# A change to a kernel

A Trainium2 kernel in Tile for eight cores. Each change is traced through the code before it is run; then its result is given, and at the end why.

## The inputs

From the reference program:

~~~python
D_MODEL = 1024
BATCH = 1
SEQ = 512
DEPTH = 1
CHUNK = 64
EPS = 1e-6
A_HEADS = 8
A_KV_HEADS = 2
A_HEAD_DIM = 64
A_GROUP = A_HEADS // A_KV_HEADS
A_WINDOW = 128
A_WINDOW_CHUNKS = A_WINDOW // CHUNK
REL_BUCKETS = 32
REL_MAX_DIST = 128
B_HEADS = 4
B_KEY_DIM = 128
B_VAL_DIM = 128
B_CONV = 4
B_CONV_CH = 2 * B_HEADS * B_KEY_DIM + B_HEADS * B_VAL_DIM
MEM_LEN = 256
X_HEADS = 4
X_HEAD_DIM = 128
N_GROUPS = 4
EXPERTS_PER_GROUP = 8
N_EXPERTS = N_GROUPS * EXPERTS_PER_GROUP
TOP_K_IN_GROUP = 2
D_EXPERT = 256
IN_SIZES = (A_HEADS * A_HEAD_DIM, A_KV_HEADS * A_HEAD_DIM, A_KV_HEADS * A_HEAD_DIM,
            B_HEADS * B_KEY_DIM, B_HEADS * B_KEY_DIM, B_HEADS * B_VAL_DIM, B_HEADS * B_VAL_DIM,
            B_HEADS, B_HEADS, D_MODEL, D_MODEL)
IN_COLS = sum(IN_SIZES)
kernel_name = "hybrid_swa_gdn_hmoe_block"
~~~

The reference program's inputs, by name, type and shape, before any split over the cores:

~~~text
x: bfloat16 [1, 512, 1024]
mem: bfloat16 [1, 256, 1024]
rel_bias_table: bfloat16 [32, 8]
norm_mix_g: bfloat16 [1, 1024]
w_in: bfloat16 [1, 1024, 4872]
a_sink: bfloat16 [1, 8]
b_conv_w: bfloat16 [1, 4, 1536]
b_A_log: bfloat16 [1, 4]
b_dt_bias: bfloat16 [1, 4]
b_norm_g: bfloat16 [1, 128]
w_up_a: bfloat16 [1, 512, 1024]
w_up_b: bfloat16 [1, 512, 1024]
w_out: bfloat16 [1, 1024, 1024]
norm_x_g: bfloat16 [1, 1024]
norm_mem_g: bfloat16 [1, 1024]
w_cq: bfloat16 [1, 1024, 512]
w_ck: bfloat16 [1, 1024, 512]
w_cv: bfloat16 [1, 1024, 512]
w_co: bfloat16 [1, 512, 1024]
norm_ffn_g: bfloat16 [1, 1024]
w_group_router: bfloat16 [1, 1024, 4]
b_group_router: bfloat16 [1, 4]
w_expert_router: bfloat16 [1, 1024, 32]
b_expert_router: bfloat16 [1, 32]
w_exp_gate: bfloat16 [1, 32, 1024, 256]
w_exp_up: bfloat16 [1, 32, 1024, 256]
w_exp_down: bfloat16 [1, 32, 256, 1024]
norm_final_g: bfloat16 [1024]
~~~

## The kernel

This version passes the check below. Parts that the changes do not touch are left out, as marked.

~~~python
import numpy as np
import ml_dtypes
import concourse.bass as bass
from concourse import mybir
BF = mybir.dt.bfloat16
F32 = mybir.dt.float32
AF = mybir.ActivationFunctionType
ALU = mybir.AluOpType
AX = mybir.AxisListType
ALLC = ("core_a", "core_b", "hbm")
GROUPS = [list(range(8))]
NEG = -30000.0
def input_shard_spec():
    return {
        "rel_bias_table": (None, ALLC),
        "a_sink": (None, ALLC),
        "b_A_log": (None, ("core_a", "core_b")),
        "b_dt_bias": (None, ("core_a", "core_b")),
        "w_ck": (None, None, ALLC),
        "w_cv": (None, None, ALLC),
        "w_exp_gate": (None, ALLC, None, None),
        "w_exp_up": (None, ALLC, None, None),
        "w_exp_down": (None, ALLC, None, None),
    }
_THR = [1, 2, 3, 4, 5, 6, 7, 8, 12, 16, 23, 32, 46, 64, 91]
def _bucket(rel):
    n = abs(rel)
    return (16 if rel > 0 else 0) + sum(n >= t for t in _THR)
def _consts():
    i = np.arange(128)
    r, c = i[:, None], i[None, :]
    same = (r // 64) == (c // 64)
    mats = {}
    mats["ident"] = np.eye(128)
    mats["ones"] = np.ones((128, 128))
    mats["U1"] = same & (r <= c)
    mats["SEL"] = same & (r > c)
    ch = np.zeros((128, 2))
    ch[:64, 0] = 1
    ch[64:, 1] = 1
    mats["CH"] = ch
    mats["MS"] = np.where(same & (r > c), 0.0, NEG)
    mats["MIT"] = np.where(same & (r <= c), 0.0, NEG)
    mats["D16"] = (r // 16) == (c // 16)
    mats["B32T"] = ((r // 32) == (c // 32)) & (r // 16 % 2 == 0) & (c // 16 % 2 == 1)
    mats["B64T"] = same & (r // 32 % 2 == 0) & (c // 32 % 2 == 1)
    mats["J"] = np.eye(128)[::-1]
    q = 127 - r
    j = np.arange(256)[None, :]
    kc = (j - 128) // 64
    qc = q // 64
    valid = (kc == qc) | (kc == qc - 1)
    mats["MR"] = np.where(valid, 0.0, NEG)
    oh = np.zeros((128, 384))
    for t in range(383):
        oh[_bucket(t - 255), t] = 1.0
    mats["OH"] = oh
    mats["FOLD"] = (r % 64) == (c % 64)
    mats["TRI"] = (r % 64) < (c % 64)
    mats["IOTA"] = np.tile(np.arange(1, 65)[None, :], (128, 1))
    offs, cols, o = {}, [], 0
    for k, m in mats.items():
        m = np.asarray(m, dtype=np.float32)
        offs[k] = (o, m.shape[1])
        cols.append(m)
        o += m.shape[1]
    return np.concatenate(cols, axis=1).astype(ml_dtypes.bfloat16), offs
def kernel(tc, ins, outs):
    import contextlib
    nc = tc.nc
    V, S, T, P, Y = nc.vector, nc.scalar, nc.tensor, nc.gpsimd, nc.sync
    out = outs[0]
    cnp, coff = _consts()
    cdram = nc.inline_tensor(cnp, name="k_consts")
    pid = nc.sync.partition_id()
    ppid = nc.gpsimd.partition_id()
    ds = bass.ds
    with contextlib.ExitStack() as st:
        pool = st.enter_context(tc.sbuf_pool(name="main", bufs=1))
        work = st.enter_context(tc.sbuf_pool(name="work", bufs=2))
        psum = st.enter_context(tc.psum_pool(name="ps", bufs=4))
        dram = st.enter_context(tc.tile_pool(name="dr", bufs=1, space=bass.MemoryType.DRAM))
        mst = st.enter_context(contextlib.ExitStack())
        cur = [mst.enter_context(tc.sbuf_pool(name="mix", bufs=1))]
        lvp = mst.enter_context(tc.sbuf_pool(name="lvp", bufs=12))
        tmp = mst.enter_context(tc.sbuf_pool(name="tmp", bufs=3))
        SH = {"x0": "s0", "AT": "s0", "x1": "s1", "GLI": "s1", "x2t": "s2", "R": "s2", "x3t": "s3", "kdz": "s3"}
        def tl(shape, dt=BF, name=None):
            return cur[0].tile(shape, dt, name=name, **({"tag": SH[name]} if name in SH else {}))
        def pl(shape, dt=BF, name=None, tag=None):
            return pool.tile(shape, dt, name=name, **({"tag": tag} if tag else {}))
        cnt = [0]
        def ps(shape=(128, 512), dt=F32, tag="a"):
            cnt[0] += 1
            return psum.tile(list(shape), dt, name=f"ps{cnt[0]}", tag=tag, bufs={"a": 4, "b": 2, "c": 2}[tag])
        def bc(ap, shape):
            return ap.to_broadcast(shape)
        x = ins["x"][0]
        xt = [tl([128, 1024], name=n) for n in ("x0", "x1", "x2t", "x3t")]
        cst = pl([128, cnp.shape[1]], name="cst")
        n1 = coff["MS"][0]
        rows = pl([64, 128], name="rows")
        V.memset(rows[:], 0.0)
        Y.dma_start(out=xt[0][:], in_=x[0:128, :])
        S.dma_start(out=cst[:, 0:n1], in_=cdram[:, 0:n1])
        for t in range(1, 4):
            Y.dma_start(out=xt[t][:], in_=x[t * 128:(t + 1) * 128, :])
        P.dma_start(out=rows[0:8, :], in_=ins["norm_mix_g"][0, :].rearrange("(a b) -> a b", b=128))
        phb = ppid // 2
        cw_ = ins["b_conv_w"][0]
        for j in range(3):
            P.dma_start(out=rows[40 + 4 * j:44 + 4 * j, :], in_=cw_[:, ds(phb * 128 + 512 * j, 128)])
        scl = tl([128, 4], name="scl")
        P.dma_start(out=scl[:, 1:2], in_=ins["b_A_log"][0, :].partition_broadcast(128))
        P.dma_start(out=scl[:, 2:3], in_=ins["b_dt_bias"][0, :].partition_broadcast(128))
        S.dma_start(out=cst[:, n1:], in_=cdram[:, n1:])
        def C(n, lo=0, hi=None):
            o, w = coff[n]
            hi = w if hi is None else hi
            return cst[:, o + lo:o + hi]
        ident = C("ident")
        hb = pid // 2
        win = ins["w_in"][0].rearrange("(k p) n -> p k n", p=128)
        wtm = tl([128, 8, 66], name="wtm")
        wk = tl([128, 8, 128], name="wk")
        wq = tl([128, 8, 128], name="wq")
        wv = tl([128, 8, 128], name="wv")
        wz = tl([128, 8, 128], name="wz")
        wsq = tl([128, 8, 64], name="wsq")
        wsk = tl([128, 8, 64], name="wsk")
        wg = tl([128, 8, 2, 128], name="wg")
        Y.dma_start(out=wtm[:, :, 64:65], in_=win[:, :, ds(hb + 2816, 1)])
        Y.dma_start(out=wtm[:, :, 65:66], in_=win[:, :, ds(hb + 2820, 1)])
        Y.dma_start(out=wtm[:, :, 0:64], in_=win[:, :, ds((pid // 4) * 64 + 640, 64)])
        Y.dma_start(out=wk[:], in_=win[:, :, ds(hb * 128 + 1280, 128)])
        Y.dma_start(out=wq[:], in_=win[:, :, ds(hb * 128 + 768, 128)])
        Y.dma_start(out=wv[:], in_=win[:, :, ds(hb * 128 + 1792, 128)])
        Y.dma_start(out=wsq[:], in_=win[:, :, ds(pid * 64, 64)])
        Y.dma_start(out=wsk[:], in_=win[:, :, ds((pid // 4) * 64 + 512, 64)])
        Y.dma_start(out=wz[:], in_=win[:, :, ds(hb * 128 + 2304, 128)])
# ... lines 141 to 143 left out
        P.dma_start(out=tabl[:], in_=ins["rel_bias_table"][:, :])
        P.dma_start(out=scl[:, 0:1], in_=ins["a_sink"][0, :].partition_broadcast(128))
        for i, n in ((1, "norm_x_g"), (2, "norm_mem_g"), (3, "norm_ffn_g")):
            P.dma_start(out=rows[i * 8:(i + 1) * 8, :], in_=ins[n][0, :].rearrange("(a b) -> a b", b=128))
        P.dma_start(out=rows[32:40, :], in_=ins["norm_final_g"][:].rearrange("(a b) -> a b", b=128))
        P.dma_start(out=rows[52:53, :], in_=ins["b_norm_g"][:, :])
# ... lines 150 to 179 left out
        for e in range(4):
            Y.dma_start(out=weg[:, e], in_=ins["w_exp_gate"][0, e].rearrange("(k p) n -> p k n", p=128))
        def const(val, name, p=128):
            t_ = pl([p, 1], F32, name=name)
            V.memset(t_[:], val)
            return t_
# ... lines 186 to 192 left out
        for i in range(14):
            T.matmul(pw[:], wz0[:, 0:128], wz0[:], start=True, stop=True)
        def gains(lo, hi, name):
            pt = ps([128, 64], BF, tag="b")
            T.transpose(pt[:], rows[:], ident[0:64, 0:64])
            c_ = pl([128, 64], F32, name=name)
            V.tensor_copy(c_[:, lo:hi], pt[:, lo:hi])
            return c_
# ... lines 201 to 204 left out
        def newton_rsqrt(dst, xv, n, scale, add, nm):
            v = work.tile([128, 8], F32, name="nv" + nm, tag="nv")
            V.tensor_scalar(v[:, 0:n], xv, scale, add, ALU.mult, ALU.add)
            y = work.tile([128, 8], F32, name="ny" + nm, tag="ny")
            t_ = work.tile([128, 8], F32, name="nt" + nm, tag="nt")
# ... lines 210 to 212 left out
            for it in range(3):
                V.tensor_tensor(t_[:, 0:n], y[:, 0:n], y[:, 0:n], ALU.mult)
                V.scalar_tensor_tensor(t_[:, 0:n], t_[:, 0:n], -0.5, v[:, 0:n], ALU.mult, ALU.mult)
                V.scalar_tensor_tensor(y[:, 0:n] if it < 2 else dst, t_[:, 0:n], 1.5, y[:, 0:n], ALU.add, ALU.mult)
            return v
        cg = gains(0, 8, "cg")
        def hnorm(src, t, dst, rs, g, tag):
            h = work.tile([128, 1024], BF, name="h", tag="h")
            V.tensor_scalar(h[:], src[:], rs, None, ALU.mult)
            pp = ps([128, 8, 128], BF, tag=tag)
            for k in range(8):
                T.transpose(pp[:, k, :], h[:, k * 128:(k + 1) * 128], ident)
            V.tensor_tensor(dst, pp[:], bc(g.unsqueeze(2), [128, 8, 128]), ALU.mult)
        def ssq(src, col, eng):
            junk = work.tile([128, 1024], BF, name="junk", tag="junk")
            if eng == "S":
                S.activation(junk[:], src[:], AF.Square, accum_out=ssx[:, col:col + 1])
            else:
                V.tensor_tensor_reduce(junk[:], src[:], src[:], 1.0, 0.0, ALU.mult, ALU.add, ssx[:, col:col + 1])
        for t in range(4):
            ssq(xt[t], t, "S" if t != 1 else "V")
            lnv = work.tile([128, 1], F32, name="lnv")
            S.activation(lnv[:], ssx[:, t:t + 1], AF.Ln, bias=eps[:], scale=1.0 / 1024)
# ... lines 236 to 241 left out
        for j in (1, 0, 2):
            P.tensor_tensor(dcv[:, j], bc(ident.unsqueeze(1), [128, 4, 128]),
                            bc(cols[:, 40 + 4 * j:44 + 4 * j].unsqueeze(2), [128, 4, 128]), ALU.mult)
        eA = tl([128, 1], F32, name="eA")
        S.activation(eA[:], scf[:, 1:2], AF.Exp)
        neA = tl([128, 1], F32, name="neA")
        V.tensor_scalar(neA[:], eA[:], -1.0, None, ALU.mult)
        def proj(w, tag, m=128):
            p_ = ps([m, 512], tag=tag)
            for k in range(8):
                T.matmul(p_[:], w(k), hT[:, k, :], start=(k == 0), stop=(k == 7))
            return p_
# ... lines 254 to 259 left out
        mab = tl([128, 4], F32, name="mab")
        V.tensor_single_scalar(mab[:], xa[:], 0.0, ALU.max)
        nab = tl([128, 4], F32, name="nab")
        V.scalar_tensor_tensor(nab[:], mab[:], -2.0, xa[:], ALU.mult, ALU.add)
# ... lines 264 to 266 left out
        NS = mybir.DependencyInfo(mybir.DependencyClass.NoSync, mybir.DependencyReason.DATA)
        def after(i, j):
            tc.add_manual_dep(i.ins, j.ins.name, NS, reason="act table order")
            return i
# ... lines 271 to 280 left out
        for nm, w, ci in (("k", wk, 1), ("q", wq, 0), ("v", wv, 2)):
# ... lines 282 to 284 left out
            if nm == "q":
                V.tensor_copy(raw[:, 4:516], p_[:])
            else:
                S.copy(raw[:, 4:516], p_[:])
            pc = ps(tag="a")
            for i in range(4):
                T.matmul(pc[:], dcv[:, ci, i, :], raw[:, 1 + i:513 + i], start=(i == 0), stop=(i == 3))
            th = tmp.tile([128, 512], BF, name=f"th{nm}", tag="t")
# ... lines 293 to 297 left out
        GU = tl([128, 4, 128], name="GU")
        GS = tl([128, 4, 128], name="GS")
# ... lines 300 to 312 left out
        pD = ps([128, 4, 128], tag="c")
        T.matmul(pD[:], C("U1"), GS[:], start=True, stop=False)
        T.matmul(pD[:], ident, bc(C("MS").unsqueeze(1), [128, 4, 128]), start=False, stop=True)
        dec = tl([128, 4, 128], name="dec")
        after(S.activation(dec[:], pD[:], AF.Exp), tblA)
        pDT = ps([128, 4, 128], tag="c")
        T.matmul(pDT[:], C("SEL"), GU[:], start=True, stop=False)
        T.matmul(pDT[:], ident, bc(C("MIT").unsqueeze(1), [128, 4, 128]), start=False, stop=True)
        decT = tl([128, 4, 128], name="decT")
        after(S.activation(decT[:], pDT[:], AF.Exp), tblA)
# ... lines 323 to 326 left out
        sqk = tmp.tile([128, 512], BF, name="sqk", tag="t")
# ... lines 328 to 350 left out
        for t in range(4):
            T.transpose(pLT[:, t, :], Lf[:, t, :], ident)
        def bm(n):
            return bc(C(n).unsqueeze(1), [128, 4, 128])
        N1 = tl([128, 4, 128], name="N1")
        V.tensor_tensor(N1[:], Lf[:], bm("D16"), ALU.mult)
        N1T = tl([128, 4, 128], name="N1T")
        V.tensor_tensor(N1T[:], pLT[:], bm("D16"), ALU.mult)
        def mm4(l, r):
            p_ = ps([128, 4, 128])
            for t in range(4):
                T.matmul(p_[:, t, :], l[:, t, :], r[:, t, :], start=True, stop=True)
            return p_
        def lv(nm):
            return lvp.tile([128, 4, 128], BF, name=nm, tag="lv")
        def evac(p_, nm, eng):
            d = lv(nm)
            if eng == "S":
                S.copy(d[:], p_[:])
            else:
                V.tensor_copy(d[:], p_[:])
            return d
        def evadd(p_, a, nm):
            d = lv(nm)
            V.tensor_tensor(d[:], p_[:], a[:], ALU.add)
            return d
# ... lines 377 to 379 left out
        N2T = evac(mm4(N1, N1T), "N2T", "V")
        P.tensor_tensor(X1[:], N1[:], bm("ident"), ALU.add)
        P.tensor_tensor(Y1[:], N1T[:], bm("ident"), ALU.add)
        LTs = tl([128, 4, 128], name="LTs")
        S.copy(LTs[:], pLT[:])
        N4 = evac(mm4(N2T, N2), "N4", "S")
        N4T = evac(mm4(N2, N2T), "N4T", "S")
# ... lines 387 to 411 left out
        GLI = tl([128, 8, 128], name="GLI")
        P.tensor_tensor(GLI[:], bc(ident.unsqueeze(1), [128, 8, 128]), bc(gcols[:, 8:16].unsqueeze(2), [128, 8, 128]), ALU.mult)
        R = tl([128, 4, 256], name="R")
        kdz = tl([128, 4, 2, 128], name="kdz")
        pk = ps([128, 4, 128], BF, tag="c")
        for t in range(4):
            T.transpose(pk[:, t, :], kT[:, t * 128:(t + 1) * 128], ident)
        pv = ps([128, 4, 128], BF, tag="c")
        for t in range(4):
            T.transpose(pv[:, t, :], vT[:, t * 128:(t + 1) * 128], ident)
        ktm = tl([128, 4, 128], name="ktm")
        S.copy(ktm[:], pk[:])
        vtm = tl([128, 4, 128], name="vtm")
        S.copy(vtm[:], pv[:])
        P.tensor_tensor(R[:, :, 0:128], vtm[:], bc(crv[:].unsqueeze(2), [128, 4, 128]), ALU.mult)
        P.tensor_tensor(R[:, :, 128:256], ktm[:], bc(crk[:].unsqueeze(2), [128, 4, 128]), ALU.mult)
        for j in range(2):
            P.tensor_tensor(kdz[:, :, j, :], ktm[:], bc(kds[:, :, j:j + 1], [128, 4, 128]), ALU.mult)
        qg = tl([128, 512], name="qg")
        P.tensor_tensor(qg[:], qT[:], gamB[:], ALU.mult)
# ... lines 432 to 441 left out
        p_ = proj(lambda k: wsq[:, k, :], "b", 64)
        aq = tl([64, 512], name="aq")
        S.activation(aq[:], p_[:], AF.Copy, scale=0.125)
        p_ = proj(lambda k: wsk[:, k, :], "b", 64)
# ... lines 446 to 451 left out
        bdr = dram.tile([1, 384], BF, name="bdr")
# ... lines 453 to 457 left out
        p_ = proj(lambda k: wz[:, k, :], "b")
        thz = tmp.tile([128, 512], BF, name="thz", tag="t")
        after(S.activation(thz[:], p_[:], AF.Tanh, scale=0.5), tblA)
        zz = tmp.tile([128, 512], BF, name="zz", tag="t")
# ... lines 462 to 468 left out
        for g in range(2):
            p_ = proj(lambda k: wg[:, k, g, :], "b")
            tg = tmp.tile([128, 512], BF, name="tg", tag="t")
# ... lines 472 to 483 left out
        PT_ = tl([128, 4, 2, 128], name="PT_")
        pya = ps([64, 512], tag="b")
        pes = tl([128, 4, 256], name="pes")
        for hf in range(2):
            p_ = ps([128, 2, 256], tag="c")
            for i in range(2):
                t = 2 * hf + i
                lo = 128 if t == 0 else 0
                T.matmul(p_[:, i, lo:], C("J"), rev[:, lo:], start=True, stop=False)
                T.matmul(p_[:, i, lo:], aq[:, t * 128:(t + 1) * 128], ak[:, t * 128 - 128 + lo:(t + 1) * 128], start=False, stop=True)
                V.reduce_max(mx[:, t:t + 1], p_[:, i, lo:], axis=AX.X)
            hs = slice(2 * hf, 2 * hf + 2)
            V.tensor_scalar(nmx[:, hs], mx[:, hs], scf[:, 0:1], -1.0, ALU.max, ALU.mult)
            for i in range(2):
                t = 2 * hf + i
                lo = 128 if t == 0 else 0
                after(S.activation(pes[:, t, lo:], p_[:, i, lo:], AF.Exp, bias=nmx[:, t:t + 1], accum_out=sm[:, t:t + 1]), tblA)
        V.tensor_scalar(es[:], nmx[:], scf[:, 0:1], None, ALU.add)
# ... lines 502 to 504 left out
        for t in range(4):
            lo = 128 if t == 0 else 0
            V.tensor_scalar(pes[:, t, lo:], pes[:, t, lo:], sm[:, t:t + 1], None, ALU.mult)
            i0 = 1 if t == 0 else 0
            ptp = ps([128, 2, 128], BF, tag="c")
            for i in range(i0, 2):
                T.transpose(ptp[:, i, :], pes[:, t, i * 128:(i + 1) * 128], ident)
            S.copy(PT_[:, t, i0:, :], ptp[:, i0:, :])
            for i in range(i0, 2):
                T.matmul(pya[:, t * 128:(t + 1) * 128], av[:, t - 1 + i, :], PT_[:, t, i, :], start=(i == i0), stop=(i == 1))
        senda = tl([64, 512], name="senda")
        S.copy(senda[:], pya[:])
        recva = pl([64, 8, 64], name="recva")
        with tc.collective(replica_groups=GROUPS, shared_outs=[recva[:]], sems=1) as cc:
# ... lines 519 to 531 left out
        AT = tl([128, 8, 128], name="AT")
        for hf in range(2):
            p_ = ps([128, 2, 256])
            for i in range(2):
                t = hf * 2 + i
                T.matmul(p_[:, i, :], wn[:, t, :], kdz[:, t].rearrange("p a b -> p (a b)"), start=True, stop=False)
                T.matmul(p_[:, i, :], ident, GLI[:, 2 * t:2 * t + 2, :].rearrange("p a b -> p (a b)"), start=False, stop=True)
            (S.copy if hf == 0 else V.tensor_copy)(AT[:, hf * 4:hf * 4 + 4, :].rearrange("p a b -> p (a b)"),
                                                   p_[:].rearrange("p a b -> p (a b)"))
        CT = tl([128, 4, 128], name="CT")
        p_ = ps([128, 4, 128])
        for t in range(4):
            T.matmul(p_[:, t, :], wn[:, t, :], aqkT[:, t, :], start=True, stop=False)
            T.matmul(p_[:, t, :], ident, qg[:, t * 128:(t + 1) * 128], start=False, stop=True)
        S.copy(CT[:], p_[:])
        Sn = [None]
        for n in range(7):
            p_ = ps([128, 128], tag="a")
            t, j = n // 2, n % 2
            T.matmul(p_[:], kdz[:, t, j, :], u0[:, t, :], start=True, stop=(n == 0))
            if n > 0:
                T.matmul(p_[:], AT[:, n, :], Sn[n][:], start=False, stop=True)
            s_ = tl([128, 128], name=f"S{n + 1}")
            V.tensor_copy(s_[:], p_[:])
# ... lines 556 to 561 left out
        for hf in range(2):
            cs_ = slice(hf * 256, hf * 256 + 256)
            po = ps([128, 256], tag="c")
            for tt in range(2):
                t = hf * 2 + tt
                T.matmul(po[:, tt * 128:(tt + 1) * 128], u0[:, t, :], aqkT[:, t, :], start=True, stop=False, skip_group_check=True)
                for j in range(2):
                    n = 2 * t + j
                    if n > 0:
                        T.matmul(po[:, (2 * tt + j) * 64:(2 * tt + j + 1) * 64], Sn[n][:], CT[:, t, j * 64:(j + 1) * 64], start=False, stop=True, skip_group_check=True)
            osq = tmp.tile([128, 256], BF, name="osq", tag="t")
            S.activation(osq[:], po[:], AF.Square)
            pn = ps([128, 256], tag="b")
            T.matmul(pn[:], C("ones"), sqq[:, cs_], start=True, stop=False)
            T.matmul(pn[:], C("ones"), osq[:], start=False, stop=True)
            lno = tmp.tile([128, 256], F32, name="lno", tag="t4")
            after(S.activation(lno[:], pn[:], AF.Ln, bias=epso[:], scale=1.0 / 128), tblB)
            ro = tmp.tile([128, 256], BF, name="ro", tag="t")
            after(S.activation(ro[:], lno[:], AF.Exp, scale=-0.5), tblB)
            oz = tmp.tile([128, 256], BF, name="oz", tag="t")
            V.tensor_tensor(oz[:], po[:], zg[:, cs_], ALU.mult)
            V.tensor_tensor(sendb[:, cs_], oz[:], ro[:], ALU.mult)
        with tc.collective(replica_groups=GROUPS, shared_outs=[recvb[:]], sems=1) as cc:
            inc = cc.remote_dma_broadcast_einops(recvb[:], sendb[:], remote_sem=cc.sems[0], rearrange="R p (S t) -> S p R t")
            cc.wait_inc(cc.sems[0], inc, acquire=[recvb[:]])
        mT = tl([128, 8, 256], name="mT")
        for t in range(2):
            ssq(memt[t], 4 + t, "V")
        newton_rsqrt(rsx[:, 4:6], ssx[:, 4:6], 2, 1.0 / 1024, 1e-6, "m")
        for t in range(2):
            hnorm(memt[t], t, mT[:, :, t * 128:(t + 1) * 128], rsx[:, 4 + t:5 + t], cols[:, 16:24], "b")
        kvs = tl([64, 256], name="kvs")
        p_ = ps([64, 256], tag="b")
        for k in range(8):
            T.matmul(p_[:], wck[:, k, :], mT[:, k, :], start=(k == 0), stop=(k == 7))
        V.tensor_copy(kvs[:], p_[:])
        p_ = ps([128, 2, 64], tag="b")
        for t in range(2):
            for k in range(8):
                T.matmul(p_[:, t, :], mT[:, k, t * 128:(t + 1) * 128], wcv[:, k, :], start=(k == 0), stop=(k == 7))
        vvs = tl([128, 2, 64], name="vvs")
        V.tensor_copy(vvs[:], p_[:])
        kg = dram.tile([8, 64, 256], BF, name="kg")
        vrec = pl([128, 2, 8, 64], name="vrec")
        with tc.collective(replica_groups=GROUPS, shared_outs=[kg[:], vrec[:]], sems=2) as cc:
            i1 = cc.remote_dma_broadcast_einops(kg[:], kvs[:], remote_sem=cc.sems[0], repeat="R p f -> S R p f")
            i2 = cc.remote_dma_broadcast_einops(vrec[:], vvs[:], remote_sem=cc.sems[1], repeat="R p i f -> S p i R f")
            cc.wait_inc(cc.sems[0], i1, acquire=[kg[:]])
            cc.wait_inc(cc.sems[1], i2, acquire=[vrec[:]])
        KT = pl([128, 4, 256], name="KT")
        P.dma_start(out=KT[:], in_=kg[:].rearrange("(h r) p f -> (r p) h f", r=2))
        xTo = pl([128, 8, 64], name="xTo")
        p_ = ps([128, 4, 128], BF, tag="b")
        for i in range(4):
            T.transpose(p_[:, i, :], xo[:, i * 128:(i + 1) * 128], ident)
        V.tensor_copy(xTo[:].rearrange("p (h i) t -> p i h t", h=2), p_[:].rearrange("p i (h t) -> p i h t", h=2))
        wrf = pl([128, 8, 36], F32, name="wrf")
        V.tensor_tensor(wrf[:], wr[:], bc(cols[:, 24:32].unsqueeze(2), [128, 8, 36]), ALU.mult)
        pA = ps([128, 8, 64], tag="b")
        for m in range(8):
            for r in range(8):
                T.matmul(pA[:, m, :], wupa[:, r, m * 128:(m + 1) * 128], recva[:, r, :], start=(r == 0), stop=(r == 7))
        ma = pl([128, 8, 64], name="ma")
        V.tensor_tensor(ma[:], pA[:], recvG[:, 0], ALU.mult)
        xoP = pl([128, 512], name="xoP")
        P.tensor_copy(xoP[:], xo[:])
        mst.close()
        cur[0] = st.enter_context(tc.sbuf_pool(name="late", bufs=1, reuse_waits="tile"))
        weu = tl([128, 4, 8, 256], name="weu")
        wed = tl([128, 4, 2, 1024], name="wed")
        for e in range(4):
            Y.dma_start(out=weu[:, e], in_=ins["w_exp_up"][0, e].rearrange("(k p) n -> p k n", p=128))
        for e in range(4):
            Y.dma_start(out=wed[:, e], in_=ins["w_exp_down"][0, e].rearrange("(k p) n -> p k n", p=128))
        mg = tl([128, 8, 64], name="mg")
        mb = tl([128, 8, 64], name="mb")
        for hf in range(2):
            ms = slice(hf * 4, hf * 4 + 4)
            pB = ps([128, 4, 64], tag="a")
            for m in range(4):
                for h in range(4):
                    T.matmul(pB[:, m, :], wupb[:, h, (hf * 4 + m) * 128:(hf * 4 + m + 1) * 128], recvb[:, 2 * h, :], start=(h == 0), stop=(h == 3))
            V.tensor_tensor(mb[:, ms], pB[:], recvG[:, 1, ms], ALU.mult)
            V.tensor_tensor(mg[:, ms], mb[:, ms], ma[:, ms], ALU.add)
        x1 = tl([128, 8, 64], F32, name="x1")
        p_ = ps([128, 8, 64], tag="a")
        for m in range(8):
            for k in range(8):
                T.matmul(p_[:, m, :], wout[:, k, m * 128:(m + 1) * 128], mg[:, k, :], start=(k == 0), stop=(k == 7))
        V.tensor_tensor(x1[:], p_[:], xTo[:], ALU.add)
        sq = tl([128, 8, 64], name="sq1")
        S.activation(sq[:], x1[:], AF.Square)
        xg = tl([128, 8, 64], name="xg1")
        V.tensor_tensor(xg[:], x1[:], bc(cols[:, 8:16].unsqueeze(2), [128, 8, 64]), ALU.mult)
        pn = ps([128, 64], tag="b")
        for k in range(8):
            T.matmul(pn[:], C("ones"), sq[:, k, :], start=(k == 0), stop=(k == 7))
        ln1 = tl([128, 64], F32, name="ln1")
        after(S.activation(ln1[:], pn[:], AF.Ln, bias=epsc[:], scale=128.0 / 1024), tblB)
        rs1 = tl([128, 64], F32, name="rs1")
        after(S.activation(rs1[:], ln1[:], AF.Exp, scale=-0.5), tblB)
        p_ = ps([128, 4, 64], tag="a")
        for m in range(4):
            for k in range(8):
                T.matmul(p_[:, m, :], wcq[:, k, m * 128:(m + 1) * 128], xg[:, k, :], start=(k == 0), stop=(k == 7))
        cq = tl([128, 4, 64], name="cq")
        V.tensor_tensor(cq[:], p_[:], bc(rs1[:].unsqueeze(1), [128, 4, 64]), ALU.mult)
        px = ps([128, 512], tag="c")
        T.matmul(px[:], ident, xoP[:], start=True, stop=False, skip_group_check=True)
        psc = ps([128, 2, 256], tag="a")
        for h in range(4):
            T.matmul(psc[(h // 2) * 64:(h // 2) * 64 + 64, h % 2, :], cq[:, h, :], KT[:, h, :], start=True, stop=True)
        for h in range(2):
            for k in range(8):
                T.matmul(px[h * 64:(h + 1) * 64, :], mg[:, k, :], wout[:, k, h * 512:(h + 1) * 512], start=False, stop=False, skip_group_check=True)
        cm = tl([128, 2], F32, name="cm")
        V.tensor_reduce(cm[:], psc[:], AX.X, ALU.max, negate=True)
        csm = tl([128, 2], F32, name="csm")
        ce = tl([128, 2, 256], name="ce")
        for h in range(2):
            after(S.activation(ce[:, h, :], psc[:, h, :], AF.Exp, bias=cm[:, h:h + 1], accum_out=csm[:, h:h + 1]), tblB)
        V.reciprocal(csm[:], csm[:])
        for h in range(2):
            V.tensor_scalar(ce[:, h, :], ce[:, h, :], csm[:, h:h + 1], None, ALU.mult)
        p_ = ps([128, 2, 2, 128], BF, tag="a")
        for h in range(2):
            for i in range(2):
                T.transpose(p_[:, h, i, :], ce[:, h, i * 128:(i + 1) * 128], ident)
        cT = tl([128, 2, 2, 128], name="cT")
        V.tensor_copy(cT[:], p_[:])
        p_ = ps([128, 4, 64], tag="a")
        for h in range(4):
            for i in range(2):
                T.matmul(p_[:, h, :], vrec[:, i, 2 * h:2 * h + 2, :].rearrange("p a b -> p (a b)"), cT[:, h % 2, i, (h // 2) * 64:(h // 2) * 64 + 64], start=(i == 0), stop=(i == 1))
        co = tl([128, 4, 64], name="co")
        V.tensor_copy(co[:], p_[:])
        p2 = ps([128, 8, 64], tag="a")
        for m in range(8):
            for k in range(4):
                T.matmul(p2[:, m, :], wco[:, k, m * 128:(m + 1) * 128], co[:, k, :], start=(k == 0), stop=(k == 3))
        for h in range(2):
            for k in range(4):
                T.matmul(px[h * 64:(h + 1) * 64, :], co[:, k, :], wco[:, k, h * 512:(h + 1) * 512], start=False, stop=(k == 3), skip_group_check=True)
        x2 = tl([128, 8, 64], F32, name="x2")
        V.tensor_tensor(x2[:], p2[:], x1[:], ALU.add)
        ss2 = tl([128, 1], F32, name="ss2")
        sqj = tl([128, 512], name="sqj")
# ... lines 709 to 716 left out
        after(S.activation(rs2[:], ln2[:], AF.Exp, scale=-0.5), tblB)
        h3 = tl([128, 512], name="h3")
        V.scalar_tensor_tensor(h3[:], px[:], rs2[:], gF[:], ALU.mult, ALU.mult)
        p_ = ps([64, 36], tag="a")
        for k in range(8):
# ... lines 722 to 724 left out
        ngm = tl([64, 1], F32, name="ngm")
        V.tensor_reduce(ngm[:], lg[:, 0:4], AX.X, ALU.max, negate=True)
        ge = tl([64, 4], F32, name="ge")
        gsum = tl([64, 1], F32, name="gsum")
        after(S.activation(ge[:], lg[:, 0:4], AF.Exp, bias=ngm[:], accum_out=gsum[:]), tblB)
        mk = tl([64, 4], F32, name="mk")
        V.tensor_scalar(mk[:], lg[:, 0:4], ngm[:], 0.0, ALU.add, ALU.is_lt)
        el = tl([64, 4, 8], F32, name="el")
        V.scalar_tensor_tensor(el[:], bc(mk[:].unsqueeze(2), [64, 4, 8]), -1e30, lg[:, 4:36].rearrange("p (a b) -> p a b", a=4), ALU.mult, ALU.add)
        elf = el[:].rearrange("p a b -> p (a b)")
        m8 = tl([64, 8], F32, name="m8")
        V.max(m8[:], elf)
        nm0 = tl([64, 1], F32, name="nm0")
        V.tensor_scalar(nm0[:], m8[:, 0:1], -1.0, None, ALU.mult)
        ex = tl([64, 32], F32, name="ex")
        after(S.activation(ex[:], elf, AF.Exp, bias=nm0[:]), tblB)
        e2 = tl([64, 1], F32, name="e2")
        lastB = after(S.activation(e2[:], m8[:, 1:2], AF.Exp, bias=nm0[:]), tblB)
        dn = tl([64, 1], F32, name="dn")
        V.scalar_tensor_tensor(dn[:], e2[:], 1.0, gsum[:], ALU.add, ALU.mult)
        V.reciprocal(dn[:], dn[:])
        sel = tl([64, 32], F32, name="sel")
        V.tensor_scalar(sel[:], elf, m8[:, 1:2], dn[:], ALU.is_ge, ALU.mult)
        cb = tl([64, 32], name="cb")
        V.tensor_tensor(cb[:], sel[:], ex[:], ALU.mult)
        tblC = after(S.preload_act_table_set("exp_and_others"), lastB)
        recv2 = tl([128, 8, 512], name="recv2")
        recvc = tl([128, 8, 4], name="recvc")
        with tc.collective(replica_groups=GROUPS, shared_outs=[recv2[:], recvc[:]], sems=2) as cc:
            i1 = cc.remote_dma_broadcast_einops(recv2[:], h3[:], remote_sem=cc.sems[0], repeat="R p f -> S p R f")
            i2 = 0
            for h in range(2):
                i2 += cc.remote_dma_broadcast_einops(recvc[h * 64:(h + 1) * 64], cb[:], remote_sem=cc.sems[1], rearrange="R p (S e) -> S p R e")
            cc.wait_inc(cc.sems[0], i1, acquire=[recv2[:]])
            cc.wait_inc(cc.sems[1], i2, acquire=[recvc[:]])
        mask = tl([128, 8, 4], name="mask")
        V.tensor_single_scalar(mask[:], recvc[:], 0.0, ALU.is_gt)
        pp = ps([128, 9, 4], tag="b")
        T.matmul(pp[:, 0:8, :], C("TRI")[0:64, :], mask[0:64], start=True, stop=False, skip_group_check=True)
        for r in range(8):
            T.matmul(pp[:, r + 1:, :], C("ones")[0:64, :], bc(mask[0:64, r:r + 1, :], [64, 8 - r, 4]), start=False, stop=(r == 7), skip_group_check=True)
        pos = tl([128, 8, 4], name="pos")
        V.scalar_tensor_tensor(pos[:], pp[:, 0:8, :], 1.0, mask[:], ALU.add, ALU.mult)
        posf = tl([128, 8, 4], F32, name="posf")
        most = tl([128, 1], I32, name="most")
        Pm = tl([128, 8, 4, 64], name="Pm")
        GT = tl([128, 8, 256], name="GT")
        cws = tl([128, 2], F32, name="cws")
        PTT = tl([128, 2, 512], name="PTT")
        Yb = tl([128, 2, 1024], name="Yb")
        hid = tl([128, 4, 2, 64], name="hid")
        the = [tl([128, 2, 128], name=f"the{j}") for j in range(2)]
        a1 = [tl([128, 2, 128], F32, name=f"a1{j}") for j in range(2)]
        part = tl([128, 8, 512], name="part")
        recv3 = tl([128, 8, 8, 64], name="recv3")
        tanhC = []
        def experts(first):
            for r in range(8):
                V.tensor_tensor(Pm[:, r], bc(C("IOTA").unsqueeze(1), [128, 4, 64]), bc(pos[:, r].unsqueeze(2), [128, 4, 64]), ALU.is_equal)
            if first:
                V.scalar_tensor_tensor(posf[:], pp[:, 0:8, :], 1.0, mask[:], ALU.add, ALU.mult)
                V.tensor_reduce(most[:], pp[:, 8, :], AX.X, ALU.max)
            pg = [ps([128, 2, 256], tag="a") for _ in range(4)]
            for r in range(8):
                for m in range(4):
                    for h in range(2):
                        hs = slice(h * 64, (h + 1) * 64)
                        T.matmul(pg[2 * h + m // 2][:, m % 2, :], recv2[hs, r, m * 128:(m + 1) * 128], Pm[hs, r].rearrange("p a b -> p (a b)"),
                                 start=(r == 0 and m % 2 == 0), stop=(r == 7), skip_group_check=True)
            for i in range(4):
                (S.copy if i % 2 == 0 else V.tensor_copy)(GT[:, 2 * i:2 * i + 2, :], pg[i][:])
            pcw = ps([128, 2, 4], tag="b")
            for j in range(2):
                for r in range(8):
                    T.matmul(pcw[:, j, :], Pm[0:64, r, 2 * j:2 * j + 2, :].rearrange("p a b -> p (a b)"), recvc[0:64, r, :], start=(r == 0), stop=(r == 7))
            pcf = pcw[:].rearrange("p a b -> p (a b)")
            V.tensor_scalar(cws[0:64, :], pcf[0:64, 0:7:6], 0.5, None, ALU.mult)
            V.tensor_scalar(cws[64:128, :], pcf[64:128, 1:8:6], 0.5, None, ALU.mult)
            ptt = ps([128, 2, 512], BF, tag="c")
            for j in range(2):
                for r in range(8):
                    T.transpose(ptt[:, j, r * 64:(r + 1) * 64], Pm[0:64, r, 2 * j:2 * j + 2, :].rearrange("p a b -> p (a b)"), ident[0:64, 0:64])
            S.copy(PTT[:], ptt[:])
            for j in range(2):
                pe_ = ps([128, 2, 4, 64], tag="b")
                for e2_ in range(2):
                    e = 2 * j + e2_
                    for m in range(4):
                        w = weg if m < 2 else weu
                        for k in range(8):
                            T.matmul(pe_[:, e2_, m, :], w[:, e, k, (m % 2) * 128:(m % 2 + 1) * 128], GT[:, k, e * 64:(e + 1) * 64], start=(k == 0), stop=(k == 7))
                gv = pe_[:, :, 0:2, :].rearrange("p e m s -> p e (m s)")
                uv = pe_[:, :, 2:4, :].rearrange("p e m s -> p e (m s)")
                th_i = S.activation(the[j][:], gv, AF.Tanh, scale=0.5)
                if first:
                    tanhC.append(after(th_i, tblC))
                V.scalar_tensor_tensor(a1[j][:], the[j][:], 1.0, gv, ALU.add, ALU.mult)
                V.tensor_tensor(hid[:, 2 * j:2 * j + 2].rearrange("p e m s -> p e (m s)"), a1[j][:], uv, ALU.mult)
                for c in range(2):
                    py = ps([128, 512], tag="a")
                    for e2_ in range(2):
                        e = 2 * j + e2_
                        for f in range(2):
                            T.matmul(py[e2_ * 64:(e2_ + 1) * 64, :], hid[:, e, f, :], wed[:, e, f, c * 512:(c + 1) * 512], start=(f == 0), stop=(f == 1), skip_group_check=True)
                    if c == 0:
                        S.activation(Yb[:, j, c * 512:(c + 1) * 512], py[:], AF.Copy, scale=cws[:, j:j + 1])
                    else:
                        V.tensor_scalar(Yb[:, j, c * 512:(c + 1) * 512], py[:], cws[:, j:j + 1], None, ALU.mult)
            for m in range(8):
                p_ = ps([128, 512], tag="a")
                for j in range(2):
                    T.matmul(p_[:], Yb[:, j, m * 128:(m + 1) * 128], PTT[:, j, :], start=(j == 0), stop=(j == 1))
                if not first:
                    V.tensor_tensor(part[:, m, :], p_[:], part[:, m, :], ALU.add)
                else:
                    (S.copy if m % 2 == 0 else V.tensor_copy)(part[:, m, :], p_[:])
        experts(True)
        nmost = nc.values_load(most[0:1, 0:1], min_val=0, max_val=512)
        with tc.If(nmost > 64):
            with tc.For_i(0, (nmost - 1) // 64):
                V.tensor_scalar(posf[:], posf[:], -64.0, None, ALU.add)
                V.tensor_copy(pos[:], posf[:])
                experts(False)
        tblD = S.preload_act_table_set("natural_log_exp_and_others")
        with tc.collective(replica_groups=GROUPS, shared_outs=[recv3[:]], sems=1) as cc:
            tot = 0
            for m in range(8):
                tot += cc.remote_dma_broadcast_einops(recv3[:, :, m, :], part[:, m, :], remote_sem=cc.sems[0], rearrange="R p (S t) -> S p R t")
            cc.wait_inc(cc.sems[0], tot, acquire=[recv3[:]])
        p_ = ps([128, 8, 64], tag="c")
        for r in range(8):
            T.matmul(p_[:], ident, recv3[:, r], start=(r == 0), stop=(r == 7))
        x3 = tl([128, 8, 64], F32, name="x3")
        V.tensor_tensor(x3[:], p_[:], x2[:], ALU.add)
        sq3 = tl([128, 8, 64], name="sq3")
        S.activation(sq3[:], x3[:], AF.Square)
        xg3 = tl([128, 8, 64], F32, name="xg3")
        V.tensor_tensor(xg3[:], x3[:], bc(cols[:, 32:40].unsqueeze(2), [128, 8, 64]), ALU.mult)
        pn = ps([128, 64], tag="b")
        for k in range(8):
            T.matmul(pn[:], C("ones"), sq3[:, k, :], start=(k == 0), stop=(k == 7))
        ln3 = tl([128, 64], F32, name="ln3")
        after(S.activation(ln3[:], pn[:], AF.Ln, bias=eps[:], scale=1.0 / 1024), tblD)
        rs3 = tl([128, 64], F32, name="rs3")
        after(S.activation(rs3[:], ln3[:], AF.Exp, scale=-0.5), tblD)
        yT = tl([128, 8, 64], name="yT")
        V.tensor_tensor(yT[:], xg3[:], bc(rs3[:].unsqueeze(1), [128, 8, 64]), ALU.mult)
        pt = ps([128, 512], BF, tag="c")
        for k in range(8):
            h = k // 4
            T.transpose(pt[h * 64:(h + 1) * 64, (k % 4) * 128:(k % 4 + 1) * 128], yT[:, k, :], ident)
        yo = tl([128, 512], name="yo")
        V.tensor_copy(yo[:], pt[:])
        recv4 = tl([128, 8, 512], name="recv4")
        with tc.collective(replica_groups=GROUPS, shared_outs=[recv4[:]], sems=1) as cc:
            inc = cc.remote_dma_broadcast_einops(recv4[:], yo[:], remote_sem=cc.sems[0], repeat="R p f -> S p R f")
            cc.wait_inc(cc.sems[0], inc, acquire=[recv4[:]])
        for h in range(2):
            (Y if h == 0 else S).dma_start(out=out[0].rearrange("(r p) (h f) -> h p r f", p=64, h=2)[h], in_=recv4[h * 64:(h + 1) * 64])
~~~

## The check

Each version is built for the chip and then run in the instruction-level simulator with its race detector on. The run must end, and the outputs must be finite and agree with the reference within bounds. A version can fail by a data race, a semaphore race, a deadlock, NaN or inf, wrong values, a read of memory that it has not written, or a refusal by the build. The simulator fills memory that was never written with NaN and refuses most reads of bytes that still belong to an earlier tile. Tile gives a tile its slot at its first write; tiles of one tag take their slots in the order in which the code first writes them, while other ready work may be reordered; a deadlock over slots is found when the kernel is built.

## Change 1, to the kernel above

~~~diff
--- before.py
+++ after.py
@@ -84,7 +84,8 @@
         cur = [mst.enter_context(tc.sbuf_pool(name="mix", bufs=1))]
         lvp = mst.enter_context(tc.sbuf_pool(name="lvp", bufs=12))
         tmp = mst.enter_context(tc.sbuf_pool(name="tmp", bufs=3))
-        SH = {"x0": "s0", "AT": "s0", "x1": "s1", "GLI": "s1", "x2t": "s2", "R": "s2", "x3t": "s3", "kdz": "s3"}
+        SH = {"x0": "s0", "AT": "s0", "x1": "s1", "GLI": "s1", "x2t": "s2", "R": "s2", "x3t": "s3", "kdz": "s3",
+              "xa1": "v0", "x3": "v0", "sq1": "v1", "sq3": "v1", "xg1": "v2", "yT": "v2", "h3": "v3", "yo": "v3"}
         def tl(shape, dt=BF, name=None):
             return cur[0].tile(shape, dt, name=name, **({"tag": SH[name]} if name in SH else {}))
         def pl(shape, dt=BF, name=None, tag=None):
@@ -627,6 +628,8 @@
         P.tensor_copy(xoP[:], xo[:])
         mst.close()
         cur[0] = st.enter_context(tc.sbuf_pool(name="late", bufs=1, reuse_waits="tile"))
+        xtra = tl([128, 8, 512], name="xtra")
+        P.memset(xtra[:], 0.0)
         weu = tl([128, 4, 8, 256], name="weu")
         wed = tl([128, 4, 2, 1024], name="wed")
         for e in range(4):
@@ -643,7 +646,7 @@
                     T.matmul(pB[:, m, :], wupb[:, h, (hf * 4 + m) * 128:(hf * 4 + m + 1) * 128], recvb[:, 2 * h, :], start=(h == 0), stop=(h == 3))
             V.tensor_tensor(mb[:, ms], pB[:], recvG[:, 1, ms], ALU.mult)
             V.tensor_tensor(mg[:, ms], mb[:, ms], ma[:, ms], ALU.add)
-        x1 = tl([128, 8, 64], F32, name="x1")
+        x1 = tl([128, 8, 64], F32, name="xa1")
         p_ = ps([128, 8, 64], tag="a")
         for m in range(8):
             for k in range(8):
@@ -778,12 +781,10 @@
         part = tl([128, 8, 512], name="part")
         recv3 = tl([128, 8, 8, 64], name="recv3")
         tanhC = []
-        def experts(first):
+        def slots():
             for r in range(8):
                 V.tensor_tensor(Pm[:, r], bc(C("IOTA").unsqueeze(1), [128, 4, 64]), bc(pos[:, r].unsqueeze(2), [128, 4, 64]), ALU.is_equal)
-            if first:
-                V.scalar_tensor_tensor(posf[:], pp[:, 0:8, :], 1.0, mask[:], ALU.add, ALU.mult)
-                V.tensor_reduce(most[:], pp[:, 8, :], AX.X, ALU.max)
+        def experts(first):
             pg = [ps([128, 2, 256], tag="a") for _ in range(4)]
             for r in range(8):
                 for m in range(4):
@@ -832,19 +833,27 @@
                         V.tensor_scalar(Yb[:, j, c * 512:(c + 1) * 512], py[:], cws[:, j:j + 1], None, ALU.mult)
             for m in range(8):
                 p_ = ps([128, 512], tag="a")
+                onS = first and m % 3 == 2
                 for j in range(2):
-                    T.matmul(p_[:], Yb[:, j, m * 128:(m + 1) * 128], PTT[:, j, :], start=(j == 0), stop=(j == 1))
-                if not first:
-                    V.tensor_tensor(part[:, m, :], p_[:], part[:, m, :], ALU.add)
+                    T.matmul(p_[:], Yb[:, j, m * 128:(m + 1) * 128], PTT[:, j, :], start=(j == 0), stop=(j == 1 and not onS))
+                if onS:
+                    T.matmul(p_[:], ident, xtra[:, m, :], start=False, stop=True)
+                    S.copy(part[:, m, :], p_[:])
                 else:
-                    (S.copy if m % 2 == 0 else V.tensor_copy)(part[:, m, :], p_[:])
-        experts(True)
+                    V.tensor_tensor((part if first else xtra)[:, m, :], p_[:], xtra[:, m, :], ALU.add)
+        V.tensor_reduce(most[:], pp[:, 8, :], AX.X, ALU.max)
+        slots()
         nmost = nc.values_load(most[0:1, 0:1], min_val=0, max_val=512)
         with tc.If(nmost > 64):
+            V.scalar_tensor_tensor(posf[:], pp[:, 0:8, :], 1.0, mask[:], ALU.add, ALU.mult)
             with tc.For_i(0, (nmost - 1) // 64):
                 V.tensor_scalar(posf[:], posf[:], -64.0, None, ALU.add)
                 V.tensor_copy(pos[:], posf[:])
+                slots()
                 experts(False)
+            V.scalar_tensor_tensor(pos[:], pp[:, 0:8, :], 1.0, mask[:], ALU.add, ALU.mult)
+            slots()
+        experts(True)
         tblD = S.preload_act_table_set("natural_log_exp_and_others")
         with tc.collective(replica_groups=GROUPS, shared_outs=[recv3[:]], sems=1) as cc:
             tot = 0
~~~

### Trace

1. The diff by hunk.
 - `SH` gains eight names in four tags: v0 (`xa1`, `x3`), v1 (`sq1`, `sq3`), v2 (`xg1`, `yT`), v3 (`h3`, `yo`). All are in the `late` pool with bufs=1.
 - A new `xtra` [128, 8, 512] BF (8192 bytes per partition) is the first tile of `late`, zeroed by `P.memset`.
 - The late `x1` takes the name `xa1`.
 - `experts` loses the building of `Pm`, now in `slots()`, and the writes of `posf` and `most`.
 - The tail of `experts` adds `xtra`: m = 2 and 5 by an identity matmul and `S.copy` in the first-flag pass, the rest by `V.tensor_tensor`.
 - `most`, `slots()`, `values_load` and the `If` now come before `experts(True)`. `pp` (PSUM tag b) is read inside the `If`, and `pos` is rebuilt there.

2. Shared tags: sizes and lifetimes. `xa1` and `x3` are F32 [128, 8, 64], 2048 bytes each. `x1` is last read in `V.tensor_tensor(x2[:], p2[:], x1[:], ALU.add)`; `x3` is written after `recv3` arrives. `sq1` is last read by the first `pn` matmuls and `xg1` by the `cq` matmuls, while `sq3` and `yT` belong to the final norm. Each pair is first written in code order, and no reader of an earlier tile needs the later one. No slot cycle arises. The name `x1` in the `xt` list is a different tile, in `mix`.

3. Is `h3` still being sent when `yo` overwrites its bytes? The send is `cc.remote_dma_broadcast_einops(recv2[:], h3[:], ...)`. Tile's release of a tile depends on all of its accessors, and the send is one. The data path agrees: `yo` depends on `recv3` from every core, each core's `part` depends on its `pg` matmuls over `recv2`, and these follow `cc.wait_inc(cc.sems[0], i1, ...)`, which waits for the senders' data. The bytes of `h3` have been read by then.

4. Space. `xtra` adds 8192 bytes. The sharing saves 2048 (`x3`) + 1024 (`sq3`) + 1024 (`yT`) + 1024 (`yo`) = 5120. Net growth is 3072 bytes. The total cannot be formed, since many tiles of `main` are declared in lines left out; the growth is small.

5. The memset. It targets SBUF, so GpSimd may execute it. Its bytes belonged to `mix` tiles and wait for their releases under `reuse_waits="tile"`. All accessors of `mix` tiles precede `mst.close()` in the code, and none consumes anything of `late`, so the wait ends. The memset is the first write of `xtra`; every later reader is tracked, whether V as `in1` or PE as moving operand. With the `If` not taken `xtra` is zero, not unwritten.

6. The tail by hand, first-flag pass. m=0: `onS` false; two matmuls j=0 (start) and j=1 (stop), then V writes `part[:, 0]` from one PSUM and one SBUF input, which VectorE permits. m=2: j=0 start, j=1 with neither flag, then `T.matmul(p_[:], ident, xtra[:, m, :], start=False, stop=True)` adds `xtra` over the same 512 fp32 columns. The first matmul cleared and set the bits on all four quadrants, so this accumulates as the Trainium skill's PSUM page states. `S.copy` evacuates. m=7: 7 % 3 = 1, the V path. With `first` False, `onS` is False for every m, and V writes `xtra[:, m] = p_ + xtra[:, m]` in place. Every `part[:, m]` is written once.

7. The overflow arithmetic. For nmost = 130 the trips are 129 // 64 = 2. `posf` is (pp+1)*mask from the intact `pp`. Trip 1 subtracts 64, so ranks 65..128 match IOTA 1..64; trip 2 subtracts 128, so ranks 129 and 130 match. Masked tokens start at 0 and go negative, matching nothing. After the loop `pos` is rebuilt by the same expression that made it first, and `slots()` rebuilds `Pm` for ranks 1..64. `experts(True)` then forms base plus `xtra`. For nmost = 64 or less, `Pm` comes from the outer `slots()`. nmost = 65 gives one trip. Up to roundings in bf16, the sum is that of the old order.

8. Does `pp`, living through the `If`, block tag b? There are two b slots and `pp` holds one. Inside `experts(False)` the b tiles are `pcw`, `pe_` (j=0), `pe_` (j=1). `pcw` is read only by the two `cws` writes; `pe_` j=0 by `the`, `a1`, `hid`. None of those readers needs the next b tile. The tiles pass through the other slot one after another: slower, without a cycle. After the `If`, `pp` has no reader. Each tile has its own bank, so reads of `pp` on V meet no PE write in its bank.

9. Tiles now first written inside `For_i`. `GT`, `cws`, `PTT`, `Yb`, `hid`, `the`, `a1` get their slots in the loop, and `posf` in the `If`. On a not-taken path the first executed writes are those in `experts(True)`, so nothing is read unwritten: `GT` from `pg`, `cws` on both partition halves, `PTT` whole, `Yb` in both c halves. Do waits for old `mix` bytes, or for the DMAs of `wed`, get lost when the branch is skipped? Tile must carry dependencies over a conditional unit; the printed lines show no explicit wait being removed, and the Trainium skill does not say how the scheduler merges the two paths. This remains the main uncertainty. Data order helps for old tiles: `recvc` depends on work well past the `mix` tiles.

10. ACT tables. The old `If` stood between the first pass's Tanhs and `tblD = S.preload_act_table_set("natural_log_exp_and_others")`. Now no block separates them and `tblD` carries no edge from `tanhC`. Can the preload be placed before a Tanh? It has no data operand, so it can. Would Tanh then read a missing entry? The Trainium skill's ScalarE page warns that a function missing from the active set gives smooth wrong results, and says a compiler pass puts a load before every activation that needs one. With that pass, an early `tblD` costs extra loads, not values. The Tanhs in the loop have no `after` edge either, and rest on the same pass. This closes on that statement, not on an edge in the kernel.

11. `values_load` moves ahead of `experts(True)`. `most` is written by V from `pp[:, 8, :]`, after the r = 7 matmul, which covers column 8. The register load follows as a tracked read. Cores may branch differently, but no collective lies inside the `If`, so the cores need not take the same branch.

12. Ranking. No certain fault was found. The residual risks are slots first taken inside a loop, 3 KiB of growth with an unknown total, and the unanchored `tblD`. The riskiest new access is the read of `xtra` in `experts(True)`, closed by `P.memset(xtra[:], 0.0)` for the skipped branch and by the in-place V add for the taken one. The forecast is that the version passes.

Verdict before the run: it passes the check (chance of passing: 69 in 100).

### Result

The version deadlocked.

~~~text
concourse.bass_interp.DeadlockException: Deadlock detected!
Tile ps94_1595 (needed by I-1481, BassTileLoopBlock from kernel.py::849) is waiting for a slot of tag 'b' of pool 'ps' (bufs=2); only 1 of that tag's slots is held (by ps89_1430), but this control-flow block can't start until as many are free as its body uses.
If the tiles on a line above must be live at the same time, raise bufs= for their tag or give some of them another tag.
Core 0, ins I-1824, InstTensorScalarPtr from kernel.py::854 deadlocked waiting for instruction I-1520, InstTensorTensor from kernel.py::786 to complete in instruction I-1824
Core 0, ins I-1824, InstTensorScalarPtr from kernel.py::854 deadlocked waiting for instruction I-1517, InstTensorTensor from kernel.py::786 to complete in instruction I-1824
Core 0, ins I-1824, InstTensorScalarPtr from kernel.py::854 deadlocked waiting for instruction I-1514, InstTensorCopy from kernel.py::851 to complete in instruction I-1824
Core 0, ins I-1825, InstTensorTensor
~~~

## Trying a fix

The message says that the block of kernel.py::849, the `For_i`, needs tile ps94 of tag 'b' but cannot start while ps89 holds one of the tag's two slots. ps89 is `pp`; four `pg` tiles follow, so ps94 is `pcw`. `pcw` and the two `pe_` make the body use both slots. The change's rebuild after the loop, line 854 `V.scalar_tensor_tensor(pos[:], pp[:, 0:8, :], ...)`, still reads `pp`, and waits for the loop's lines 786 and 851. Loop waits for slot, slot for read, read for loop. The message is cut after I-1825. Step 8 counted slots tile by tile, whereas a block asks for them at its start. The repair here is to end every read of `pp` before the `If` and keep the first ranks: `pos` stays untouched and the loop gets its own rank tile.

~~~diff
--- before.py
+++ after.py
@@ -770,4 +770,5 @@
         V.scalar_tensor_tensor(pos[:], pp[:, 0:8, :], 1.0, mask[:], ALU.add, ALU.mult)
         posf = tl([128, 8, 4], F32, name="posf")
+        posl = tl([128, 8, 4], name="posl")
         most = tl([128, 1], I32, name="most")
         Pm = tl([128, 8, 4, 64], name="Pm")
@@ -782,7 +783,7 @@
         recv3 = tl([128, 8, 8, 64], name="recv3")
         tanhC = []
-        def slots():
+        def slots(rank):
             for r in range(8):
-                V.tensor_tensor(Pm[:, r], bc(C("IOTA").unsqueeze(1), [128, 4, 64]), bc(pos[:, r].unsqueeze(2), [128, 4, 64]), ALU.is_equal)
+                V.tensor_tensor(Pm[:, r], bc(C("IOTA").unsqueeze(1), [128, 4, 64]), bc(rank[:, r].unsqueeze(2), [128, 4, 64]), ALU.is_equal)
         def experts(first):
             pg = [ps([128, 2, 256], tag="a") for _ in range(4)]
@@ -843,15 +844,14 @@
                     V.tensor_tensor((part if first else xtra)[:, m, :], p_[:], xtra[:, m, :], ALU.add)
         V.tensor_reduce(most[:], pp[:, 8, :], AX.X, ALU.max)
-        slots()
+        V.scalar_tensor_tensor(posf[:], pp[:, 0:8, :], 1.0, mask[:], ALU.add, ALU.mult)
+        slots(pos)
         nmost = nc.values_load(most[0:1, 0:1], min_val=0, max_val=512)
         with tc.If(nmost > 64):
-            V.scalar_tensor_tensor(posf[:], pp[:, 0:8, :], 1.0, mask[:], ALU.add, ALU.mult)
             with tc.For_i(0, (nmost - 1) // 64):
                 V.tensor_scalar(posf[:], posf[:], -64.0, None, ALU.add)
-                V.tensor_copy(pos[:], posf[:])
-                slots()
+                V.tensor_copy(posl[:], posf[:])
+                slots(posl)
                 experts(False)
-            V.scalar_tensor_tensor(pos[:], pp[:, 0:8, :], 1.0, mask[:], ALU.add, ALU.mult)
-            slots()
+            slots(pos)
         experts(True)
         tblD = S.preload_act_table_set("natural_log_exp_and_others")
~~~

All three reads of `pp` now precede the `If`, so both b slots can be free when the loop starts. `pos` still holds the first ranks when `slots(pos)` rebuilds `Pm`, and `posf` remains exact fp32. The new tile `posl` adds 64 bytes per partition. Left over are the total of space and risks that the deadlock may have hidden: tiles such as `GT` and `Yb` first written inside the loop, and `tblD` without an edge. A pass is the likelier result. Chance of passing: 80 in 100.

The patched version passed the check.

The run confirms that the deadlock is gone and that values agree; it was not run on a chip. The patch cures the fault for the check, since no read of `pp` is left in or behind the `If`. It gives up only the placing of `posf` inside the `If`: that instruction now runs on every path. `xtra`, the early loop and the shared tags stay. Moving `posf` and splitting off `posl` were not tested apart. The message asks only that the slot be free when the `For_i` starts; the read for `posf` stood inside the `If` but ahead of the loop, and the message does not say whether that read would have held the slot.

## Why change 1 failed

The deciding rule, as the message puts it for the `For_i` here: this control-flow block can't start until as many slots of the tag are free as its body uses. A tile that is read behind the loop keeps its slot throughout the loop, so with two `b` slots and a body that uses both, no `b` tile that the body itself does not use may live across it. The first kernel kept to this: it read `pp` for `posf` and `most` inside `experts(True)`, before its `If`.

On a chip. The build stops while the instructions are being ordered, so no program exists and nothing reaches a chip.

The trace in hindsight. Step 8 went wrong. It asked the right question, found that `pp` holds one of two `b` slots, listed `pcw` and the two `pe_` tiles, and concluded: "The tiles pass through the other slot one after another: slower, without a cycle." That treats the loop body as straight-line code that needs one slot at a time. The step did not ask whether a loop may begin with fewer free slots than its body uses; the message states that it may not.

The step also noted "After the `If`, `pp` has no reader", but the reader that matters sits inside the `If`, after the `For_i`. Step 7 had described that rebuild of `pos` without carrying it to the slot count. Two slots, one held across the loop, and a body that uses the same tag were all printed.

Step 4's byte counts recount correctly. Two risks kept in step 12, `tblD` without an edge and tiles first written in the loop, are also present in the patched version, which passed, so neither made this failure. Step 3 says that `cc.wait_inc` waits; it only announces the count, and the `pg` matmuls, as later reads of `recv2`, wait for it, so the step's conclusion holds.

To carry over. When a change moves a loop or adds a read after one, check that the tiles live across the loop that its body does not use leave enough slots free in each tag the loop body uses: the message requires as many free slots as the body uses before the block starts.
